# A change to a kernel

A Trainium2 kernel in Tile. Each change is traced through the code before it is run; then its result is given, and at the end why.

## The inputs

From the reference program:

~~~python
D_MODEL = 2048
BATCH = 1
SEQ = 256
DEPTH = 1
N_HEADS = 16
N_KV_HEADS = 4
HEAD_DIM = 128
ROPE_DIM = HEAD_DIM // 4
ROPE_THETA = 500000.0
IDX_HEADS = 16
IDX_DIM = 64
IDX_ROPE_DIM = IDX_DIM // 4
TOPK_MAX = 256
Q_BLOCK = 128
D_INNER = 2 * D_MODEL
SSM_HEAD_DIM = 64
SSM_HEADS = D_INNER // SSM_HEAD_DIM
SSM_GROUPS = 8
SSM_STATE = 128
CONV_WIDTH = 4
CHUNK = 128
CONV_CH = D_INNER + 2 * SSM_GROUPS * SSM_STATE
D_FF = 5504
LN_EPS = 1e-5
RMS_EPS = 1e-5
DEEPNORM_ALPHA = (2 * DEPTH) ** 0.25
DEEPNORM_BETA = (8 * DEPTH) ** -0.25
IN_WIDTHS = (N_HEADS * HEAD_DIM, N_KV_HEADS * HEAD_DIM, N_KV_HEADS * HEAD_DIM,
             IDX_HEADS * IDX_DIM, IDX_DIM, IDX_HEADS,
             D_INNER, CONV_CH, SSM_HEADS, 2 * D_MODEL)
W_IN_TOTAL = sum(IN_WIDTHS)
kernel_name = "hybrid_dsa_mamba2_macaron_deepnorm"
_first_inputs = setup_inputs
~~~

The reference program's inputs, by name, type and shape:

~~~text
x: float32 [1, 256, 2048]
ln1_g: float32 [1, 2048]
ln1_b: float32 [1, 2048]
ffn1_w_gu: float32 [1, 2048, 11008]
ffn1_w_down: float32 [1, 5504, 2048]
w_in: float32 [1, 2048, 18576]
conv_w: float32 [1, 4, 6144]
conv_b: float32 [1, 6144]
dt_bias: float32 [1, 64]
A_log: float32 [1, 64]
D_skip: float32 [1, 64]
ssm_norm_w: float32 [1, 4096]
w_o_attn: float32 [1, 2048, 2048]
w_o_ssm: float32 [1, 4096, 2048]
w_out: float32 [1, 2048, 2048]
ln2_g: float32 [1, 2048]
ln2_b: float32 [1, 2048]
ffn2_w_gu: float32 [1, 2048, 11008]
ffn2_w_down: float32 [1, 5504, 2048]
ln3_g: float32 [1, 2048]
ln3_b: float32 [1, 2048]
~~~

## The kernel

This version passes the check below. Parts that the changes do not touch are left out, as marked.

~~~python
import math
from contextlib import ExitStack
import numpy as np
import concourse.bass as bass
import concourse.tile as tile
from concourse import mybir
from concourse._compat import with_exitstack
F32 = mybir.dt.float32
FR = mybir.dt.float32r
I32 = mybir.dt.int32
AF = mybir.ActivationFunctionType
ALU = mybir.AluOpType
AX = mybir.AxisListType
P = 128
S = 256
NT = 2
D = 2048
DC = D // P
# ... lines 19 to 22 left out
NH = 64
N_HEADS = 16
N_KV = 4
IDX_HEADS = 16
N_TOP = 64
ALPHA = 2.0 ** 0.25
LN_EPS = 1e-5
RMS_EPS = 1e-5
NEG_CAUSAL = -2.0e38
NEG_TAKEN = -3.0e38
# ... lines 33 to 39 stand in the diff
B0 = XS0 + DI
C0 = B0 + 1024
DT0 = C0 + 1024
GA0 = DT0 + NH
GS0 = GA0 + D
def _r(a, n):
    return np.arange(a, a + n)
def _gu_cols():
    out = []
    for b in range(0, DFF, 256):
        n = min(256, DFF - b)
        out.append(np.concatenate([_r(b, n), _r(DFF + b, n)]))
# ... lines 52 to 54 left out
def _in_cols():
# ... lines 56 to 59 left out
    blocks["ga"] = [_r(GA0 + c, 512) for c in range(0, D, 512)]
    blocks["gs"] = [_r(GS0 + c, 512) for c in range(0, D, 512)]
    ssd = []
    for g in range(G):
        ssd.append(np.concatenate([_r(B0 + 128 * g, 128), _r(C0 + 128 * g, 128)]))
        ssd.append(_r(XS0 + 512 * g, 512))
        ssd.append(_r(Z0 + 512 * g, 512))
    blocks["ssd"] = ssd
    return blocks
IN_ORDER = ("att", "ga", "ssd", "gs")
def _chunks(nk, n, lead=False):
# ... lines 71 to 77 left out
def _offsets(cols, nk):
    offs, at = [], 0
# ... lines 80 to 84 left out
    def __init__(self, w, off, nk, n, act, done, name, start=None, lead=False):
        self.w, self.off, self.nk, self.n, self.act, self.done, self.name = w, off, nk, n, act, done, name
        self.start, self.lead = start, lead
@with_exitstack
def hybrid_layer(ctx: ExitStack, tc: tile.TileContext, A, out, dbg=None):
# ... lines 90 to 92 left out
    slots = ctx.enter_context(tc.tile_pool(name="slots", bufs=8))
    rawp = ctx.enter_context(tc.tile_pool(name="rawp", bufs=3))
    splitp = ctx.enter_context(tc.tile_pool(name="splitp", bufs=4))
    tmp = ctx.enter_context(tc.tile_pool(name="tmp", bufs=1))
    psg = ctx.enter_context(tc.tile_pool(name="psg", bufs=4, space=bass.MemoryType.PSUM))
    psa = ctx.enter_context(tc.tile_pool(name="psa", bufs=4, space=bass.MemoryType.PSUM))
    dram = ctx.enter_context(tc.tile_pool(name="dram", bufs=1, space=bass.MemoryType.DRAM))
    ctx.enter_context(tc.manual_schedule())
    uid = [0]
    def nm(s):
        uid[0] += 1
        return f"{s}_{uid[0]}"
    def slot(shape, dt=F32, name="slot"):
        return slots.tile(shape, dt, name=nm(name), tag="slot")
    def unit(i, shape=(P, 512), dt=F32):
        return tmp.tile(list(shape), dt, name=nm(f"u{i}"), tag=f"u{i}")
    def aux(shape=(P, 512)):
        return psa.tile(list(shape), F32, name=nm("aux"), tag="aux")
# ... lines 111 to 115 left out
    rows = consts.tile([P, 192], F32, name="rows")
    ident = cst[:, 0:128]
    tri = cst[:, 128:256]
    negT = cst[:, 256:384]
    lnp = par[:, 0:64].rearrange("p (k c) -> p k c", k=4)
    norm_w = par[:, 64:96]
# ... lines 122 to 129 stand in the diff
                try:
                    next(ch[0])
# ... lines 132 to 143 stand in the diff
            ck = pc["chunk"]
            raw = rawp.tile([P, CHUNK], F32, name=nm("raw"), tag="raw")
            nc.sync.dma_start(raw[:, :ck * n], bass.AP(tensor=job.w.tensor,
                                                       offset=job.w.offset + job.off + k0 * n * P,
# ... lines 148 to 164 stand in the diff
        for c0, cn in _chunks(job.nk, job.n, job.lead):
            for k0 in range(c0, c0 + cn, pk):
                pieces.append(dict(job=job, k0=k0, nk=min(pk, c0 + cn - k0), chunk=cn if k0 == c0 else 0))
        job.count = len(pieces) - job.first
    def begin(j):
        j.ps = [psg.tile([P, 512], F32, name=nm("ps"), tag="ps") for _ in range(NT)]
        if j.start:
            fast.append(j.start())
    def mm(i, tset):
        pc = pieces[i]
        j = pc["job"]
        for kk in range(pc["nk"]):
            kc = pc["k0"] + kk
            hi, lo = j.act(kc)
            st, sp = kc == 0, kc == j.nk - 1
            for t in tset:
                o = j.ps[t][:, :j.n]
                xh, xl = hi[:, t * P:(t + 1) * P], lo[:, t * P:(t + 1) * P]
                nc.tensor.matmul(o, xh, pc["hi"][:, kk, :], start=st, stop=False, skip_group_check=True)
                nc.tensor.matmul(o, xh, pc["lo"][:, kk, :], start=False, stop=False, skip_group_check=True)
# ... lines 185 to 191 stand in the diff
        for j in jobs_:
            if not skip:
                begin(j)
            run_pieces(j, skip, j.count)
            skip = 0
            j.done(j.ps)
    def rsqrt1(y, v):
        w = tmp.tile([P, 2], F32, name=nm("nw1"), tag="nw1", bufs=2)
        a = w[:, 0:1]
        nc.vector.tensor_scalar(y.bitcast(I32), v.bitcast(I32), 1, None, op0=ALU.logical_shift_right)
        nc.vector.tensor_scalar(y.bitcast(I32), y.bitcast(I32), -1.0, float(0x5F3759DF), op0=ALU.mult, op1=ALU.add)
        for _ in range(3):
            nc.vector.scalar_tensor_tensor(a, y, v, y, op0=ALU.mult, op1=ALU.mult)
            nc.vector.tensor_scalar(a, a, -0.5, 1.5, op0=ALU.mult, op1=ALU.add)
            nc.vector.tensor_mul(y, y, a)
    def ln_stats(stats, t):
        w = tmp.tile([P, 8], F32, name=nm("ve"), tag="ve", bufs=2)
        mv, var, rstd, nmr = w[:, 0:2], w[:, 2:3], w[:, 3:4], w[:, 4:5]
        nc.vector.bn_aggr(mv, stats[:, t])
        nc.vector.tensor_scalar(var, mv[:, 1:2], LN_EPS, None, op0=ALU.add)
        rsqrt1(rstd, var)
        nc.vector.scalar_tensor_tensor(nmr, mv[:, 0:1], -1.0, rstd, op0=ALU.mult, op1=ALU.mult)
# ... lines 214 to 220 stand in the diff
        def norm(t):
            jl.evac(t)
            rstd, nmr = ln_stats(stats, t)
            for c in range(4):
                cs = slice(c * 512, (c + 1) * 512)
                nc.scalar.activation(y[:, t, cs], y[:, t, cs], AF.Identity, bias=nmr, scale=rstd)
        def turn(c, t):
            pt = aux((P, 4, P))
            for k in range(4):
                nc.tensor.transpose(pt[:, k], y[:, t, (4 * c + k) * P:(4 * c + k + 1) * P], ident)
            f = unit(t, (P, 4, P))
            hi, lo = (v[:, 4 * c:4 * c + 4, t * P:(t + 1) * P] for v in (tiles["hi"], tiles["lo"]))
            for k in range(4):
                kc = 4 * c + k
                nc.vector.tensor_scalar(f[:, k], pt[:, k], lnp[:, 2 * which, kc:kc + 1],
                                        lnp[:, 2 * which + 1, kc:kc + 1], op0=ALU.mult, op1=ALU.add)
            nc.scalar.copy(hi, f)
            (nc.gpsimd if c else nc.vector).tensor_sub(lo, f, hi.bitcast(F32))
# ... lines 239 to 243 left out
        act["hi"] = tiles["hi"] = slot([P, DC, S], FR, "act_hi")
        act["lo"] = tiles["lo"] = slot([P, DC, S], FR, "act_lo")
# ... lines 246 to 248 left out
        f = jn.first
# ... lines 250 to 262 left out
        fast.append(rest())
        def store():
            for _ in range(5):
                yield
            gb = slot([P, 2, D], F32, "gb")
            r = A["lnrows"]
            nc.gpsimd.dma_start(gb, bass.AP(tensor=r.tensor, offset=r.offset + 2 * which * D,
                                            ap=[[0, P], [D, 2], [1, D]]))
            yield
            yield
            for t in range(NT):
                for cb in range(4):
                    cs = slice(cb * 512, (cb + 1) * 512)
                    nc.gpsimd.tensor_mul(y[:, t, cs], y[:, t, cs], gb[:, 0, cs])
# ... lines 277 to 283 stand in the diff
        r = {}
        def start():
            if cb == 0:
                fin["y"] = slot([P, NT, D], F32, "y")
                fin["stats"] = tmp.tile([P, NT, 4, 6], F32, name=nm("stats"), tag="stats")
            for t in range(NT):
                r[t] = unit(4 + t)
                nc.scalar.dma_start(r[t], res[t * P:(t + 1) * P, cs])
            yield
        def evac(t):
            yt = fin["y"][:, t, cs]
            nc.vector.scalar_tensor_tensor(yt, r[t], ALPHA, j.ps[t], op0=ALU.mult, op1=ALU.add)
            nc.vector.bn_stats(fin["stats"][:, t, cb, :], yt)
        def done(ps):
            def work():
                for t in range(NT):
                    evac(t)
                    yield
            fast.append(work())
        j.start, j.evac, j.done = start, evac, done
        return j
    def ffn(wgu, wdn, get_act, res):
        ht = {}
        fin = {}
        def h_tiles(q):
            if q not in ht:
                nk = min(16, FC - 16 * q)
                ht[q] = (slot([P, nk, S], FR, "h_hi"), slot([P, nk, S], FR, "h_lo"))
            return ht[q]
        def gu_done(b, w):
# ... lines 314 to 327 stand in the diff
                        for t in range(NT):
                            nc.tensor.transpose(pt[:, ff, t * P:(t + 1) * P], hs[t][:, ff * P:(ff + 1) * P], ident)
                    kc = 2 * b
# ... lines 331 to 336 stand in the diff
        def h_act(kc):
            hi, lo = ht[kc // 16]
            return hi[:, kc % 16], lo[:, kc % 16]
        jobs_ = []
        for b, (off, nk, n) in enumerate(_offsets(_gu_cols(), DC)):
            jobs_.append(Gemm(wgu, off, nk, n, get_act, gu_done(b, n // 2), "gu"))
        for b, (off, nk, n) in enumerate(_offsets(_plain_cols(D), FC)):
            jobs_.append(with_norm(Gemm(wdn, off, nk, n, h_act, None, "dn"), b, res, fin))
        return jobs_, fin
    act = {}
    def get_act(kc):
# ... lines 348 to 354 stand in the diff
        [("qi", 12, 4, 0), ("k", 0, 2, 256)],
        [("k", 2, 2, 0), ("v", 0, 2, 256)],
        [("v", 2, 2, 0), ("q", 0, 2, 256)],
        [("q", 2, 4, 0)],
        [("q", 6, 4, 0)],
        [("q", 10, 4, 0)],
        [("q", 14, 2, 0)],
    ]
    def rope(ev, t, off, nh, hd):
# ... lines 364 to 366 left out
        u = unit(2, (P, 2, 256))
        xv = ev[:, off:off + nh * hd].rearrange("p (h d) -> p h d", d=hd)
        a = u[:, 0, :nh * rot].rearrange("p (h d) -> p h d", d=rot)
        b = u[:, 1, :nh * rot].rearrange("p (h d) -> p h d", d=rot)
        bc = lambda v, n: v[:, None, :].to_broadcast([P, nh, n])
# ... lines 372 to 375 left out
    WIDTH = {"ki": 64, "wi": 16, "dt": 64, "qi": 64, "q": 128, "k": 128, "v": 128}
    def att_done(b):
        segs = ATT_SEGS[b]
        def first():
            mx["qT"] = slot([P, N_HEADS, S], F32, "qT")
            kv = slot([P, 4096], F32, "kv")
            at = slot([P, 320], F32, "tables")
# ... lines 383 to 390 left out
        def work(ps):
            evs = []
            spans = [(off, off + nh * WIDTH[k]) for k, _, nh, off in segs if k != "v"]
            c0, c1 = min(x[0] for x in spans), max(x[1] for x in spans)
            for t in range(NT):
                ev = unit(t)
# ... lines 397 to 402 left out
                        nc.vector.tensor_copy(sm["wi"][:, t], ps[t][:, off:off + 16])
# ... lines 404 to 413 left out
            for k, h0, nh, off in segs:
                if k == "ki":
# ... lines 416 to 420 left out
                    pt = aux((P, S))
# ... lines 422 to 425 left out
                elif k in ("q", "k", "qi"):
                    dst = mx[k + "T"]
                    h, ncol = (h0 // 2, nh // 2) if k == "qi" else (h0, nh)
                    for c in range(0, ncol, 2):
                        pt = aux((P, 2, S))
# ... lines 431 to 440 left out
        def f(ps):
            if b == 0:
                first()
            fast.append(work(ps))
        return f
    def dt_work():
        w = unit(6, (P, 4, 2 * NH))
        x_ = sm["dt"].rearrange("p t h -> p (t h)")
        e, s, s2, acc = (w[:, i] for i in range(4))
        ea = sm["ea"]
        nc.vector.scalar_tensor_tensor(e, x_, -1.0, x_, op0=ALU.mult, op1=ALU.min)
        nc.scalar.activation(e, e, AF.Exp)
        nc.scalar.activation(ea, rows[:, 64:128], AF.Exp)
        yield
        nc.vector.tensor_scalar(s2, e, 2.0, None, op0=ALU.add)
# ... lines 456 to 458 left out
        nc.vector.tensor_scalar(acc, s2, 2.0 / 19, 2.0 / 17, op0=ALU.mult, op1=ALU.add)
        yield
        for k in (15, 13, 11, 9, 7, 5, 3, 1):
            nc.vector.tensor_mul(acc, acc, s2)
            nc.vector.tensor_scalar(acc, acc, 2.0 / k, None, op0=ALU.add)
# ... lines 464 to 466 left out
        nc.vector.scalar_tensor_tensor(x_, x_, 0.0, acc, op0=ALU.max, op1=ALU.add)
        dta = w[:, 0].rearrange("p (t h) -> p t h", t=NT)
        for t in range(NT):
            nc.vector.scalar_tensor_tensor(dta[:, t], sm["dt"][:, t], -1.0, ea, op0=ALU.mult, op1=ALU.mult)
        yield
        pa = aux((P, 3, NH))
        for t in range(NT):
# ... lines 474 to 479 stand in the diff
        nc.vector.tensor_scalar(ea, ea, 0.25, None, op0=ALU.mult)
        nc.vector.tensor_scalar(x_, x_, 0.5, None, op0=ALU.mult)
        nc.vector.tensor_scalar(sm["dh"], rows[:, 128:192], 0.5, None, op0=ALU.mult)
        yield
        pt = aux((P, NT, P))
        for t in range(NT):
            nc.tensor.transpose(pt[:NH, t], sm["a"][:, t], ident)
        at = unit(6, (P, NT, P))
        nc.scalar.copy(at[:NH], pt[:NH])
        yield
        nc.scalar.dma_start(adr.rearrange("t h l -> h t l"), at[:NH])
    def indexer():
        sc = mx["sc"] = unit(4, (P, NT, S))
        am = mx["am"] = unit(5, (P, NT, S))
        low = mx["low"]
        for t in range(NT):
            nk = (t + 1) * P
            nh = 512 // nk
            for h0 in range(0, IDX_HEADS, 2 * nh):
                lgs = [aux((P, nh, nk)) for _ in range(2)]
                for j in range(nh):
                    for o in range(2):
# ... lines 502 to 519 stand in the diff
            nc.vector.tensor_scalar(fill, low, -1.0, -NEG_CAUSAL, op0=ALU.add, op1=ALU.mult)
            nc.vector.tensor_mul(sc[:, t, dg], sc[:, t, dg], low)
            nc.vector.tensor_add(sc[:, t, dg], sc[:, t, dg], fill)
            yield
            for i in range(N_TOP // 8):
                m8 = tmp.tile([P, 8], F32, name=nm("m8"), tag="m8", bufs=2)
# ... lines 526 to 530 left out
            nc.vector.tensor_mul(am[:, t, dg], am[:, t, dg], low)
            nc.vector.tensor_scalar(am[:, t, :nk], am[:, t, :nk], -1.0, -MASKED, op0=ALU.add, op1=ALU.mult)
            yield
    def attention():
        mx["at_hi"] = slot([P, N_HEADS, S], FR, "at_hi")
        mx["at_lo"] = slot([P, N_HEADS, S], FR, "at_lo")
        todo = [(kv, t) for kv in range(N_KV) for t in range(NT)]
        live, n = [], 0
        while todo or live:
            if todo and n % 5 == 0:
                live.append(attend(*todo.pop(0)))
            n += 1
            for u in list(live):
                try:
                    next(u)
                except StopIteration:
                    live.remove(u)
            yield
    def attend(kv, t):
        scale = P ** -0.5
        nk = (t + 1) * P
        nh = 512 // nk
        ts_ = slice(t * P, nk)
        st = tmp.tile([P, 3, 4], F32, name=nm("st"), tag="st", bufs=2)
# ... lines 555 to 561 left out
        for j0, sp in sps:
# ... lines 563 to 565 left out
            pr += [p_[:, j] for j in range(nh)]
            if j0 + nh < 4:
                yield
        nc.vector.tensor_scalar(st[:, 0], st[:, 0], -scale, None, op0=ALU.mult)
        yield
        for j in range(4):
            nc.scalar.activation(pr[j], pr[j], AF.Exp, bias=st[:, 0, j:j + 1], scale=scale,
                                 accum_out=st[:, 1, j:j + 1])
        yield
        nc.vector.reciprocal(st[:, 2], st[:, 1])
        for j in range(4):
            nc.vector.tensor_scalar(pr[j], pr[j], st[:, 2, j:j + 1], None, op0=ALU.mult)
        yield
        pv, pend = None, []
        for c in range(t + 1):
            pt = aux((P, 4, P))
            for j in range(4):
                nc.tensor.transpose(pt[:, j], pr[j][:, c * P:(c + 1) * P], ident)
            pT = unit(4 - c, (P, 4, P))
            nc.scalar.copy(pT, pt)
            pend.append(pT)
            if c:
                pv = aux((P, 4, P))
                nc.tensor.matmul(pv, mx["V"][:, 0, kv * P:(kv + 1) * P], pend[0], start=True, stop=False)
            yield
        if pv is None:
            pv = aux((P, 4, P))
        nc.tensor.matmul(pv, mx["V"][:, t, kv * P:(kv + 1) * P], pend[t], start=t == 0, stop=True)
# ... lines 594 to 606 stand in the diff
        def work(ps):
            for t in range(NT):
                m = mx["ga"][:, t, cb * 512:(cb + 1) * 512]
                nc.vector.scalar_tensor_tensor(m, m, 1.0, ps[t], op0=ALU.add, op1=ALU.mult)
                yield
        return lambda ps: fast.append(work(ps))
    def os_done(cb):
        cs = slice(cb * 512, (cb + 1) * 512)
        def work(ps):
            if cb == 0:
# ... lines 617 to 697 stand in the diff
        hs = slice(8 * g, 8 * g + 8)
# ... lines 699 to 814 stand in the diff
        def f(kc):
            if name == "s":
                return mx["s_hi", kc // 16][:, kc % 16], mx["s_lo", kc // 16][:, kc % 16]
            return mx[name + "_hi"][:, kc], mx[name + "_lo"][:, kc]
        return f
    ic = _in_cols()
    gin = {k: [(A["in_" + k], o) for o in _offsets(ic[k], DC)] for k in IN_ORDER}
    def in_jobs(key, done, sel=slice(None)):
        return [Gemm(w, o[0], o[1], o[2], get_act, done(i), key) for i, (w, o) in list(enumerate(gin[key]))[sel]]
    def ssd_done(i):
        return (bc_done, x_done, z_done)[i % 3](i // 3)
    x = A["x"]
    scr1 = dram.tile([S, D], F32, name="scr1")
    scr2 = dram.tile([S, D], F32, name="scr2")
# ... lines 829 to 836 stand in the diff
    j_os = plain(A["os"], from_mx("s"), DI // P, os_done)
    fin2 = {}
    j_ow = plain(A["ow"], from_mx("m"), DC, lambda cb: None)
    for cb, j in enumerate(j_ow):
        with_norm(j, cb, scr1, fin2)
    f2, fin3 = ffn(A["gu2"], A["dn2"], get_act, scr2)
    f1[0].lead = True
    for js in (f1, j_att, j_ga, j_s0, j_oa, j_s1, j_gs, j_os, j_ow, f2):
# ... lines 845 to 847 left out
    xr = slot([P, DC, S], F32, "xr")
    act["hi"] = slot([P, DC, S], FR, "x_hi")
    act["lo"] = slot([P, DC, S], FR, "x_lo")
    for q in range(8):
        ks = slice(2 * q, 2 * q + 2)
        nc.sync.dma_start(xr[:, ks], A["xT"][:, ks])
# ... lines 854 to 860 stand in the diff
    def run_to_norm(js):
        run(js[:-1])
        begin(js[-1])
        run_pieces(js[-1], 0, js[-1].count - 2)
    run_to_norm(f1)
    boundary(f1[-1], j_att[0], fin1, 0, scr1)
    run(j_att[1:])
    run(j_ga)
    run(j_s0)
    run(j_oa)
# ... lines 871 to 876 stand in the diff
    run(f2[1:-1])
    jl = f2[-1]
    begin(jl)
    gb = slot([P, 2, D], F32, "gb")
# ... lines 881 to 887 stand in the diff
        jl.evac(t)
        rstd, nmr = ln_stats(fin3["stats"], t)
        for cb in range(4):
            cs = slice(cb * 512, (cb + 1) * 512)
            yt = y[:, t, cs]
            nc.scalar.activation(yt, yt, AF.Identity, bias=nmr, scale=rstd)
            nc.vector.tensor_mul(yt, yt, gb[:, 0, cs])
            (nc.gpsimd if cb % 2 else nc.vector).tensor_add(yt, yt, gb[:, 1, cs])
            nc.sync.dma_start(out[t * P:(t + 1) * P, cs], yt)
    for t in range(NT):
        for i in range(len(pieces) - 4, len(pieces)):
            mm(i, [t])
        finish(t)
def pack(w, cols, lead=False):
    nk = w.shape[0] // P
    out = []
    for b, c in enumerate(cols):
# ... lines 905 to 907 left out
def _consts():
# ... lines 909 to 914 left out
    for at, rot in ((512, 32), (640, 16)):
        inv = (1.0 / (500000.0 ** (np.arange(0, rot, 2, dtype=np.float32) / np.float32(rot)))).astype(np.float32)
        ang = np.arange(S, dtype=np.float32)[:, None] * inv[None, :]
        cs, sn = np.cos(ang).astype(np.float32), np.sin(ang).astype(np.float32)
# ... lines 919 to 944 left out
def kernel(**inputs):
# ... lines 946 to 948 left out
    arrays, args = {}, {}
    for name, a in layout(inputs).items():
        arrays[f"in_{name}_dram"] = a
        args[name] = nc.dram_tensor(f"in_{name}_dram", a.shape, mybir.dt.from_np(a.dtype), kind="ExternalInput").ap()
# ... lines 953 to 957 left out
~~~

## The check

Each version is built for the chip and then run in the instruction-level simulator with its race detector on. The run must end, and the outputs must be finite and agree with the reference within bounds. A version can fail by a data race, a semaphore race, a deadlock, NaN or inf, wrong values, a read of memory that it has not written, or a refusal by the build. The simulator fills memory that was never written with NaN and refuses most reads of bytes that still belong to an earlier tile. Tile gives a tile its slot at its first write; tiles of one tag take their slots in the order in which the code first writes them, while other ready work may be reordered; a deadlock over slots is found when the kernel is built.

## Change 1, to the kernel above

~~~diff
--- before.py
+++ after.py
@@ -33,7 +33,6 @@
 MASKED = -1.0e30
 CHUNK = 2048
 PIECE = 1024
-LOOK = 3
 Q0, K0, V0, QI0, KI0, WI0 = 0, 2048, 2560, 3072, 4096, 4160
 Z0 = 4176
 XS0 = Z0 + DI
@@ -122,8 +121,8 @@
     conv_w = par[:, 96:288].rearrange("p (c j) -> p c j", j=4)
     conv_b = par[:, 288:336]
     pieces = []
-    state = {"split": 0}
-    fast, slow = [], []
+    state = {"hi": 0, "lo": 0}
+    fast, slow, side = [], [], []
     def step():
         for ch in (fast, slow):
             while ch:
@@ -132,12 +131,17 @@
                     break
                 except StopIteration:
                     ch.pop(0)
+        for g in list(side):
+            try:
+                next(g)
+            except StopIteration:
+                side.remove(g)
     def drain(ch):
         while ch:
             for _ in ch[0]:
                 pass
             ch.pop(0)
-    def split_piece(i):
+    def high(i):
         pc = pieces[i]
         job, k0, nk, n = pc["job"], pc["k0"], pc["nk"], pc["job"].n
         if pc["chunk"]:
@@ -148,17 +152,23 @@
                                                        ap=[[ck * n, P], [1, ck * n]]))
             state["raw"], state["raw_k0"] = raw, k0
         a = (k0 - state["raw_k0"]) * n
-        src = state["raw"][:, a:a + nk * n]
+        pc["src"] = state["raw"][:, a:a + nk * n]
         hi = splitp.tile([P, PIECE], FR, name=nm("hi"), tag="hi")
+        nc.scalar.copy(hi[:, :nk * n], pc["src"])
+        pc["hi"] = hi[:, :nk * n].rearrange("p (k n) -> p k n", n=n)
+    def low_(i):
+        pc = pieces[i]
+        n, nk = pc["job"].n, pc["nk"]
         lo = splitp.tile([P, PIECE], FR, name=nm("lo"), tag="lo")
-        nc.scalar.copy(hi[:, :nk * n], src)
-        nc.vector.tensor_sub(lo[:, :nk * n], src, hi[:, :nk * n].bitcast(F32))
-        pc["hi"] = hi[:, :nk * n].rearrange("p (k n) -> p k n", n=n)
         pc["lo"] = lo[:, :nk * n].rearrange("p (k n) -> p k n", n=n)
-    def split_to(i):
-        while state["split"] <= min(len(pieces) - 1, i):
-            split_piece(state["split"])
-            state["split"] += 1
+        nc.vector.tensor_sub(pc["lo"], pc["src"].rearrange("p (k n) -> p k n", n=n), pc["hi"].bitcast(F32))
+    def split_to(ih, il):
+        while state["hi"] <= min(len(pieces) - 1, ih):
+            high(state["hi"])
+            state["hi"] += 1
+        while state["lo"] <= min(len(pieces) - 1, il):
+            low_(state["lo"])
+            state["lo"] += 1
     def add_job(job):
         pk = PIECE // job.n
         job.first = len(pieces)
@@ -185,7 +195,7 @@
                 nc.tensor.matmul(o, xl, pc["hi"][:, kk, :], start=False, stop=sp, skip_group_check=True)
     def run_pieces(j, a, b):
         for i in range(j.first + a, j.first + b):
-            split_to(i + (LOOK if i > j.first + 2 or not a else LOOK - 1))
+            split_to(i + 3, i + 2)
             step()
             mm(i, range(NT))
     def run(jobs_, skip=0):
@@ -214,7 +224,7 @@
         return rstd, nmr
     def boundary(jl, jn, fin, which, scratch):
         n = jl.first + jl.count
-        split_to(n + 1)
+        split_to(n + 1, n + 1)
         drain(fast)
         y, stats = fin["y"], fin["stats"]
         tiles = {}
@@ -277,7 +287,7 @@
                     nc.gpsimd.tensor_add(y[:, t, cs], y[:, t, cs], gb[:, 1, cs])
                     yield
                 nc.gpsimd.dma_start(scratch[t * P:(t + 1) * P, :], y[:, t, :])
-        slow.append(store())
+        side.append(store())
         run([jn], skip=2)
     def with_norm(j, cb, res, fin):
         cs = slice(cb * 512, (cb + 1) * 512)
@@ -314,14 +324,13 @@
             def f(ps):
                 nf = w // P
                 def work():
-                    hs = []
+                    hs = [unit(t, (P, 256)) for t in range(NT)]
                     for t in range(NT):
-                        s_ = unit(t, (P, 256))
-                        nc.scalar.activation(s_[:, :w], ps[t][:, :w], AF.Silu)
-                        h = unit(2 + t, (P, 256))
-                        nc.vector.scalar_tensor_tensor(h[:, :w], s_[:, :w], 0.5, ps[t][:, w:2 * w], op0=ALU.mult,
-                                                       op1=ALU.mult)
-                        hs.append(h)
+                        nc.scalar.activation(hs[t][:, :w], ps[t][:, :w], AF.Silu)
+                    yield
+                    for t in range(NT):
+                        nc.vector.scalar_tensor_tensor(hs[t][:, :w], hs[t][:, :w], 0.5, ps[t][:, w:2 * w],
+                                                       op0=ALU.mult, op1=ALU.mult)
                     yield
                     pt = aux((P, 2, S))
                     for ff in range(nf):
@@ -331,6 +340,7 @@
                     hi, lo = h_tiles(kc // 16)
                     k_ = slice(kc % 16, kc % 16 + nf)
                     nc.scalar.copy(hi[:, k_], pt[:, :nf])
+                    yield
                     nc.vector.tensor_sub(lo[:, k_], pt[:, :nf], hi[:, k_].bitcast(F32))
                 fast.append(work())
             return f
@@ -348,7 +358,7 @@
         return act["hi"][:, kc], act["lo"][:, kc]
     mx = {}
     sm = {n: consts.tile(sh, F32, name="sm_" + n) for n, sh in dict(
-        wi=[P, NT, IDX_HEADS], dt=[P, NT, NH], a=[P, NT, NH], wx=[P, NH], ea=[P, NH], dh=[P, NH]).items()}
+        wi=[P, NT, IDX_HEADS], dt=[P, NT, NH], a=[P, NT, NH], wx=[P, NH], ea=[P, NH], dh=[P, NH], na=[P, NT, NH]).items()}
     ATT_SEGS = [
         [("ki", 0, 1, 0), ("wi", 0, 1, 64), ("dt", 0, 1, 80), ("qi", 0, 4, 144)],
         [("qi", 4, 8, 0)],
@@ -474,6 +484,7 @@
             nc.tensor.matmul(pa[:, t], tri, dta[:, t], start=True, stop=True)
         nc.tensor.matmul(pa[:, 2], tri[:, 127:128].to_broadcast([P, P]), dta[:, 0], start=True, stop=True)
         nc.scalar.copy(sm["a"], pa[:, 0:2])
+        nc.scalar.mul(sm["na"], pa[:, 0:2], -1.0)
         nc.vector.tensor_sub(sm["wx"], pa[:, 2], sm["a"][:, 0])
         nc.scalar.activation(sm["wx"], sm["wx"], AF.Exp)
         nc.scalar.activation(ea, sm["a"][:, 1], AF.Exp)
@@ -502,18 +513,21 @@
                         hp = slice(64 * o, 64 * o + 64)
                         nc.tensor.matmul(lgs[o][:, j], mx["qiT"][hp, h0 // 2 + j, t * P:(t + 1) * P],
                                          mx["kiT"][hp, :nk], start=True, stop=True)
+                rs = [unit((3, 6)[o], (P, nh, nk)) for o in range(2)]
                 for o in range(2):
-                    r = unit((3, 6)[o], (P, nh, nk))
-                    nc.scalar.activation(r, lgs[o], AF.Relu, scale=64 ** -0.5 * IDX_HEADS ** -0.5)
+                    nc.scalar.activation(rs[o], lgs[o], AF.Relu, scale=64 ** -0.5 * IDX_HEADS ** -0.5)
+                yield
+                for o in range(2):
                     for j in range(nh):
                         h = h0 + 2 * j + o
                         w = sm["wi"][:, t, h:h + 1]
                         if h == 0:
-                            nc.vector.tensor_scalar(sc[:, t, :nk], r[:, j], w, None, op0=ALU.mult)
+                            nc.vector.tensor_scalar(sc[:, t, :nk], rs[o][:, j], w, None, op0=ALU.mult)
                         else:
-                            nc.vector.scalar_tensor_tensor(sc[:, t, :nk], r[:, j], w, sc[:, t, :nk], op0=ALU.mult,
-                                                           op1=ALU.add)
-                    yield
+                            nc.vector.scalar_tensor_tensor(sc[:, t, :nk], rs[o][:, j], w, sc[:, t, :nk],
+                                                           op0=ALU.mult, op1=ALU.add)
+                    if o == 0:
+                        yield
             dg = slice(t * P, nk)
             row = sc[:, t, :nk]
             fill = unit(6, (P, P))
@@ -594,13 +608,21 @@
         yield
         hi, lo = mx["at_hi"][:, 4 * kv:4 * kv + 4, ts_], mx["at_lo"][:, 4 * kv:4 * kv + 4, ts_]
         nc.scalar.copy(hi, pv)
+        yield
         nc.vector.tensor_sub(lo, pv, hi.bitcast(F32))
-    def gate_done(key, cb):
+    def ga_done(cb):
         def work(ps):
             if cb == 0:
-                mx[key] = slot([P, NT, D], F32, key)
-            for t in range(NT):
-                nc.scalar.activation(mx[key][:, t, cb * 512:(cb + 1) * 512], ps[t], AF.Tanh, scale=0.5)
+                mx["ga"] = slot([P, NT, D], F32, "ga")
+            for t in range(NT):
+                nc.scalar.activation(mx["ga"][:, t, cb * 512:(cb + 1) * 512], ps[t], AF.Tanh, scale=0.5)
+                yield
+        return lambda ps: fast.append(work(ps))
+    def gs_done(cb):
+        def work(ps):
+            mx["gs", cb] = [unit((2, 0, 4, 6)[cb] + t) for t in range(NT)]
+            for t in range(NT):
+                nc.scalar.activation(mx["gs", cb][t], ps[t], AF.Tanh, scale=0.5)
                 yield
         return lambda ps: fast.append(work(ps))
     def oa_done(cb):
@@ -617,81 +639,76 @@
                 mx["m_hi"] = slot([P, DC, S], FR, "m_hi")
                 mx["m_lo"] = slot([P, DC, S], FR, "m_lo")
             for t in range(NT):
-                m, g = mx["ga"][:, t, cs], mx["gs"][:, t, cs]
+                g = mx["gs", cb][t]
                 nc.vector.scalar_tensor_tensor(g, g, 1.0, ps[t], op0=ALU.add, op1=ALU.mult)
-                (nc.gpsimd if t == 0 else nc.vector).tensor_add(m, m, g)
-                yield
+            yield
+            for t in range(NT):
+                m = mx["ga"][:, t, cs]
+                (nc.gpsimd if t == 0 else nc.vector).tensor_add(m, m, mx["gs", cb][t])
+            yield
+            low = None
             for c in range(4 * cb, 4 * cb + 4, 2):
                 pt = aux((P, 2, S))
                 for i in range(2):
                     for t in range(NT):
                         nc.tensor.transpose(pt[:, i, t * P:(t + 1) * P],
                                             mx["ga"][:, t, (c + i) * P:(c + i + 1) * P], ident)
+                if low:
+                    low()
                 hi, lo = mx["m_hi"][:, c:c + 2], mx["m_lo"][:, c:c + 2]
                 nc.scalar.mul(hi, pt, 0.5)
-                nc.vector.scalar_tensor_tensor(lo, pt, 0.5, hi.bitcast(F32), op0=ALU.mult, op1=ALU.subtract)
-                yield
+                low = lambda lo=lo, pt=pt, hi=hi: nc.vector.scalar_tensor_tensor(
+                    lo, pt, 0.5, hi.bitcast(F32), op0=ALU.mult, op1=ALU.subtract)
+                yield
+            low()
         return lambda ps: fast.append(work(ps))
     zz = {}
     bct = {}
-    def conv2(pt, cts, dst):
-        a = unit(2, (P, 2, S))
+    def conv_steps(evs, c0, cts, dst, a):
+        pt = aux((P, 2, S))
+        for i in range(2):
+            for t in range(NT):
+                nc.tensor.transpose(pt[:, i, t * P:(t + 1) * P], evs[t][:, (c0 + i) * P:(c0 + i + 1) * P], ident)
         for i, ct in enumerate(cts):
             nc.scalar.activation(a[:, i], pt[:, i], AF.Identity, bias=conv_b[:, ct:ct + 1],
                                  scale=conv_w[:, ct, 3:4])
-        for i, ct in enumerate(cts):
-            for j in (2, 1, 0):
-                d = 3 - j
-                nc.vector.scalar_tensor_tensor(a[:, i, d:], pt[:, i, :S - d], conv_w[:, ct, j:j + 1], a[:, i, d:],
-                                               op0=ALU.mult, op1=ALU.add)
-            if i == 0:
-                yield
+        yield
+        for n, (j, i) in enumerate(((2, 0), (2, 1), (1, 0), (1, 1), (0, 0), (0, 1))):
+            d, ct = 3 - j, cts[i]
+            nc.vector.scalar_tensor_tensor(a[:, i, d:], pt[:, i, :S - d], conv_w[:, ct, j:j + 1], a[:, i, d:],
+                                           op0=ALU.mult, op1=ALU.add)
+            if n == 2:
+                yield
+        yield
         nc.scalar.activation(dst, a, AF.Tanh, scale=0.5)
         yield
         nc.vector.scalar_tensor_tensor(dst, dst, 1.0, a, op0=ALU.add, op1=ALU.mult)
-    def ssd_evac(ps, n):
-        evs = []
-        for t in range(NT):
-            ev = unit(t)
-            nc.scalar.copy(ev[:, :n], ps[t][:, :n])
-            evs.append(ev)
-        return evs
-    def to_channels(evs, c0):
-        pt = aux((P, 2, S))
-        for i in range(2):
-            for t in range(NT):
-                nc.tensor.transpose(pt[:, i, t * P:(t + 1) * P], evs[t][:, (c0 + i) * P:(c0 + i + 1) * P], ident)
-        return pt
+        yield
     def bc_done(g):
         def work(ps):
             if "ssd" not in mx:
                 mx["ssd"] = slot([P, 8, 512], F32, "ssd")
-            evs = ssd_evac(ps, 256)
+            ev = unit(3, (P, NT, 256))
+            for t in range(NT):
+                nc.scalar.copy(ev[:, t], ps[t][:, :256])
             bct[g] = mx["ssd"][:, 6 + g % 2].rearrange("p (c s) -> p c s", c=2)
             yield
-            pt = to_channels(evs, 0)
-            yield from conv2(pt, (32 + g, 40 + g), bct[g])
+            yield from conv_steps([ev[:, t] for t in range(NT)], 0, (32 + g, 40 + g), bct[g], unit(2, (P, 2, S)))
         return lambda ps: fast.append(work(ps))
     def x_done(g):
-        def work(ps):
-            evs = ssd_evac(ps, 512)
-            slow.append(ssd(g, evs))
-            yield
-        return lambda ps: fast.append(work(ps))
+        return lambda ps: side.append(ssd(g, ps))
     def z_done(g):
         def work(ps):
             zz[g] = mx["ssd"][:, 4:6]
             for t in range(NT):
                 nc.scalar.activation(zz[g][:, t], ps[t], AF.Tanh, scale=0.5)
+            yield
+            for t in range(NT):
                 nc.vector.scalar_tensor_tensor(zz[g][:, t], zz[g][:, t], 1.0, ps[t], op0=ALU.add, op1=ALU.mult)
                 yield
         return lambda ps: fast.append(work(ps))
-    def ssd(g, evs):
+    def ssd(g, ps):
         half = g // 4
-        if g % 4 == 0:
-            mx["s_hi", half] = slot([P, 16, S], FR, "s_hi")
-            mx["s_lo", half] = slot([P, 16, S], FR, "s_lo")
-        s_hi, s_lo = mx["s_hi", half], mx["s_lo", half]
         buf = mx["ssd"]
         xs = buf[:, 0:2].rearrange("p a (c s) -> p (a c) s", s=S)
         dec = buf[:, 2:4].rearrange("p a (h l) -> p (a h) l", l=P)
@@ -699,116 +716,117 @@
         h8 = lambda v: v.rearrange("p (h d) -> p h d", d=64)
         bc8 = lambda v: v[:, :, None].to_broadcast([P, 8, 64])
         tsl = [slice(t * P, (t + 1) * P) for t in range(NT)]
+        bT, cT = bct[g][:, 0], bct[g][:, 1]
         v = {}
+        def evac():
+            if g % 4 == 0:
+                mx["s_hi", half] = slot([P, 16, S], FR, "s_hi")
+                mx["s_lo", half] = slot([P, 16, S], FR, "s_lo")
+            v["ev"] = [unit(t) for t in range(NT)]
+            for t in range(NT):
+                nc.scalar.copy(v["ev"][t], ps[t])
+        def conv(q):
+            if q not in v:
+                v[q] = conv_steps(v["ev"], 2 * q, (4 * g + 2 * q, 4 * g + 2 * q + 1), xs[:, 2 * q:2 * q + 2],
+                                  unit(2 + q, (P, 2, S)))
+            next(v[q])
         def decay_load(t):
             nc.scalar.dma_start(dec, bass.AP(tensor=adr.tensor, offset=adr.offset + (t * NH + 8 * g) * P,
                                              ap=[[0, P], [P, 8], [1, P]]))
+        def decay_mask():
+            nc.gpsimd.tensor_add(dec, dec, negT[:, None, :].to_broadcast([P, 8, P]))
+        def decay_exp(t, q):
+            for j in range(4 * q, 4 * q + 4):
+                nc.scalar.activation(dec[:, j], dec[:, j], AF.Exp, bias=sm["na"][:, t, 8 * g + j:8 * g + j + 1])
         def heads(t):
             px = aux()
             for c in range(4):
                 nc.tensor.transpose(px[:, c * P:(c + 1) * P], xs[:, c, tsl[t]], ident)
-            v["xdt"], v["xd"] = unit(3), unit(4)
-            nc.vector.tensor_mul(h8(v["xdt"]), h8(px), bc8(sm["dt"][:, t, hs]))
-            nc.scalar.copy(v["xd"], px)
-            small = tmp.tile([P, 2, P], F32, name=nm("cb"), tag="k1")
+            v["xdt", t], v["xd", t] = unit(t), unit(4 + t)
+            nc.vector.tensor_mul(h8(v["xdt", t]), h8(px), bc8(sm["dt"][:, t, hs]))
+            nc.scalar.copy(v["xd", t], px)
+        def skip(t):
+            nc.gpsimd.tensor_mul(h8(v["xd", t]), h8(v["xd", t]), bc8(sm["dh"][:, hs]))
+        def cross(t):
             pcb = aux((P, 2, P))
             nc.tensor.matmul(pcb[:, 0], bT[:, tsl[t]], cT[:, tsl[t]], start=True, stop=True)
             if t == 0:
+                v["small"] = tmp.tile([P, 2, P], F32, name=nm("cb"), tag="k1")
                 nc.tensor.transpose(pcb[:, 1], bT[:, 0:P], ident)
-                v["btok"] = small[:, 1]
-                nc.scalar.copy(small[:, 1], pcb[:, 1])
-            v["cb"] = small[:, 0]
-            nc.scalar.mul(v["cb"], pcb[:, 0], 0.25)
-        def seg(t, q):
-            for j in range(4 * q, 4 * q + 4):
-                nc.vector.scalar_tensor_tensor(dec[:, j], dec[:, j], sm["a"][:, t, 8 * g + j:8 * g + j + 1], negT,
-                                               op0=ALU.subtract, op1=ALU.add)
-        def expo(q):
-            nc.scalar.activation(dec[:, 4 * q:4 * q + 4], dec[:, 4 * q:4 * q + 4], AF.Exp)
-        def mix(q):
-            dq = dec[:, 4 * q:4 * q + 4]
-            nc.gpsimd.tensor_mul(dq, dq, v["cb"][:, None, :].to_broadcast([P, 4, P]))
-        def diag():
-            py = aux()
+                nc.scalar.copy(v["small"][:, 1], pcb[:, 1])
+            nc.scalar.mul(v["small"][:, t], pcb[:, 0], 0.25)
+        def weigh():
+            v["xw"] = unit(6)
+            nc.gpsimd.tensor_mul(h8(v["xw"]), h8(v["xdt", 0]), bc8(sm["wx"][:, hs]))
+        def mix(t):
+            nc.gpsimd.tensor_mul(dec, dec, v["small"][:, t, None, :].to_broadcast([P, 8, P]))
+        def to_state():
+            pst = aux()
+            nc.tensor.matmul(pst, v["small"][:, 1], v["xw"], start=True, stop=True)
+            v["st"] = unit(7)
+            nc.scalar.copy(v["st"], pst)
+        def diag(t):
+            v["py"] = aux()
             for h in range(8):
-                nc.tensor.matmul(py[:, h * 64:(h + 1) * 64], dec[:, h], v["xdt"][:, h * 64:(h + 1) * 64], start=True,
-                                 stop=True, skip_group_check=True)
-            v["y"] = unit(6)
-            nc.vector.tensor_add(v["y"], py, v["xd"])
+                nc.tensor.matmul(v["py"][:, h * 64:(h + 1) * 64], dec[:, h], v["xdt", t][:, h * 64:(h + 1) * 64],
+                                 start=True, stop=True, skip_group_check=True)
+        def add_diag(t):
+            nc.vector.tensor_add(v["xd", t], v["py"], v["xd", t])
+        def from_state():
+            po = aux()
+            nc.tensor.matmul(po, cT[:, tsl[1]], v["st"], start=True, stop=True)
+            v["yo"] = unit(6)
+            nc.vector.tensor_mul(h8(v["yo"]), h8(po), bc8(sm["ea"][:, hs]))
+        def add_state():
+            nc.gpsimd.tensor_add(v["xd", 1], v["xd", 1], v["yo"])
+        def gate(t):
+            nc.gpsimd.tensor_mul(v["xd", t], v["xd", t], zz[g][:, t])
+        def square(t):
+            v["rs"] = tmp.tile([P, 4], F32, name=nm("rs"), tag="rs", bufs=2)
+            nc.scalar.activation(unit(6), v["xd", t], AF.Square, accum_out=v["rs"][:, 0:1])
         def rms():
-            rs = tmp.tile([P, 2], F32, name=nm("rs"), tag="rs", bufs=2)
-            nc.scalar.activation(unit(5), v["y"], AF.Square, accum_out=rs[:, 0:1])
-            nc.vector.tensor_scalar(rs[:, 0:1], rs[:, 0:1], 1.0 / (4 * 512), RMS_EPS, op0=ALU.mult, op1=ALU.add)
-            rsqrt1(rs[:, 1:2], rs[:, 0:1])
-            nc.vector.tensor_scalar(v["y"], v["y"], rs[:, 1:2], 0.5, op0=ALU.mult, op1=ALU.mult)
-        def put(t):
-            pt = aux((P, 4, P))
+            x_, y, a = (v["rs"][:, i:i + 1] for i in range(3))
+            nc.vector.tensor_scalar(x_, x_, 1.0 / (4 * 512), RMS_EPS, op0=ALU.mult, op1=ALU.add)
+            nc.vector.tensor_scalar(y.bitcast(I32), x_.bitcast(I32), 1, None, op0=ALU.logical_shift_right)
+            nc.vector.tensor_scalar(y.bitcast(I32), y.bitcast(I32), -1.0, float(0x5F3759DF), op0=ALU.mult,
+                                    op1=ALU.add)
+            for it in range(3):
+                nc.gpsimd.tensor_mul(a, y, y)
+                nc.gpsimd.tensor_mul(a, a, x_)
+                nc.gpsimd.tensor_scalar(a, a, -0.5, 1.5, op0=ALU.mult, op1=ALU.add)
+                nc.gpsimd.tensor_mul(y, y, a)
+            nc.gpsimd.tensor_scalar(y, y, 0.5, None, op0=ALU.mult)
+            v["r"] = y
+        def normed(t):
+            nc.scalar.mul(v["xd", t], v["xd", t], v["r"])
+        def put_hi(t):
+            v["yt"] = aux((P, 4, P))
             for c in range(4):
-                nc.tensor.transpose(pt[:, c], v["y"][:, c * P:(c + 1) * P], ident)
+                nc.tensor.transpose(v["yt"][:, c], v["xd", t][:, c * P:(c + 1) * P], ident)
+            for c in range(4):
+                nc.scalar.activation(mx["s_hi", half][:, 4 * (g % 4) + c, tsl[t]], v["yt"][:, c], AF.Identity,
+                                     scale=norm_w[:, 4 * g + c:4 * g + c + 1])
+        def put_lo(t):
             for c in range(4):
                 k = 4 * (g % 4) + c
-                nw = norm_w[:, 4 * g + c:4 * g + c + 1]
-                nc.scalar.activation(s_hi[:, k, tsl[t]], pt[:, c], AF.Identity, scale=nw)
-                nc.vector.scalar_tensor_tensor(s_lo[:, k, tsl[t]], pt[:, c], nw, s_hi[:, k, tsl[t]].bitcast(F32),
+                nc.vector.scalar_tensor_tensor(mx["s_lo", half][:, k, tsl[t]], v["yt"][:, c],
+                                               norm_w[:, 4 * g + c:4 * g + c + 1],
+                                               mx["s_hi", half][:, k, tsl[t]].bitcast(F32),
                                                op0=ALU.mult, op1=ALU.subtract)
-        decay_load(0)
-        for q in range(2):
-            pt = to_channels(evs, 2 * q)
-            yield from conv2(pt, (4 * g + 2 * q, 4 * g + 2 * q + 1), xs[:, 2 * q:2 * q + 2])
-        bT, cT = bct[g][:, 0], bct[g][:, 1]
-        yield
-        heads(0)
-        nc.gpsimd.tensor_mul(h8(v["xd"]), h8(v["xd"]), bc8(sm["dh"][:, hs]))
-        xw = unit(5)
-        nc.gpsimd.tensor_mul(h8(xw), h8(v["xdt"]), bc8(sm["wx"][:, hs]))
-        seg(0, 0)
-        expo(0)
-        yield
-        seg(0, 1)
-        expo(1)
-        mix(0)
-        yield
-        mix(1)
-        pst = aux()
-        nc.tensor.matmul(pst, v["btok"], xw, start=True, stop=True)
-        st = unit(7)
-        nc.scalar.copy(st, pst)
-        yield
-        diag()
-        yield
-        while g not in zz:
-            yield
-        nc.gpsimd.tensor_mul(v["y"], v["y"], zz[g][:, 0])
-        decay_load(1)
-        y0 = v["y"]
-        heads(1)
-        nc.gpsimd.tensor_mul(h8(v["xd"]), h8(v["xd"]), bc8(sm["dh"][:, hs]))
-        yield
-        v["y"] = y0
-        rms()
-        yield
-        put(0)
-        seg(1, 0)
-        expo(0)
-        yield
-        seg(1, 1)
-        expo(1)
-        mix(0)
-        po = aux()
-        nc.tensor.matmul(po, cT[:, tsl[1]], st, start=True, stop=True)
-        yield
-        mix(1)
-        yo = unit(5)
-        nc.vector.tensor_mul(h8(yo), h8(po), bc8(sm["ea"][:, hs]))
-        yield
-        diag()
-        nc.vector.tensor_add(v["y"], v["y"], yo)
-        yield
-        nc.gpsimd.tensor_mul(v["y"], v["y"], zz[g][:, 1])
-        yield
-        rms()
-        yield
-        put(1)
+        plan = (
+            (0, evac), (1, decay_load, 0), (1, conv, 0), (2, conv, 0), (2, conv, 1), (3, conv, 0), (3, conv, 1),
+            (3, decay_mask), (4, conv, 0), (4, conv, 1), (5, conv, 0), (5, decay_exp, 0, 0), (5, conv, 1),
+            (6, conv, 1), (7, decay_exp, 0, 1), (8, heads, 0), (8, cross, 0), (9, mix, 0), (9, heads, 1),
+            (9, weigh), (10, skip, 0), (11, to_state), (11, diag, 0), (12, add_diag, 0), (12, cross, 1),
+            (12, decay_load, 1), (13, gate, 0), (14, square, 0), (14, decay_mask), (15, rms), (15, decay_exp, 1, 0),
+            (16, decay_exp, 1, 1), (17, mix, 1), (17, from_state), (18, normed, 0), (18, skip, 1), (19, put_hi, 0),
+            (20, put_lo, 0), (20, diag, 1), (21, add_diag, 1), (22, add_state), (22, gate, 1), (23, square, 1),
+            (24, rms), (26, normed, 1), (27, put_hi, 1), (28, put_lo, 1))
+        for n in range(29):
+            for at, f, *args in plan:
+                if at == n:
+                    f(*args)
+            yield
     def plain(w, key_act, nk, done):
         return [Gemm(w, off, k, n, key_act, done(i), "w") for i, (off, k, n) in enumerate(_offsets(_plain_cols(D), nk))]
     def from_mx(name):
@@ -829,8 +847,8 @@
     adr = dram.tile([NT, NH, P], F32, name="adr")
     f1, fin1 = ffn(A["gu1"], A["dn1"], get_act, x)
     j_att = in_jobs("att", att_done)
-    j_ga = in_jobs("ga", lambda cb: gate_done("ga", cb))
-    j_gs = in_jobs("gs", lambda cb: gate_done("gs", cb))
+    j_ga = in_jobs("ga", ga_done)
+    j_gs = in_jobs("gs", gs_done)
     j_s0 = in_jobs("ssd", ssd_done, slice(0, 12))
     j_s1 = in_jobs("ssd", ssd_done, slice(12, 24))
     j_oa = plain(A["oa"], from_mx("at"), DC, oa_done)
@@ -854,7 +872,7 @@
         nc.scalar.copy(act["hi"][:, ks], xr[:, ks])
         nc.vector.tensor_sub(act["lo"][:, ks], xr[:, ks], act["hi"][:, ks].bitcast(F32))
         if q < 3:
-            split_to(q)
+            split_to(q, q)
     nc.scalar.dma_start(par, A["par"])
     r = A["rows"]
     nc.scalar.dma_start(rows, bass.AP(tensor=r.tensor, offset=r.offset, ap=[[0, P], [1, 192]]))
@@ -871,6 +889,7 @@
     run(j_s1)
     run(j_gs)
     drain(slow)
+    drain(side)
     run(j_os)
     run_to_norm(j_ow)
     boundary(j_ow[-1], f2[0], fin2, 1, scr2)
@@ -881,7 +900,7 @@
     r = A["lnrows"]
     nc.scalar.dma_start(gb, bass.AP(tensor=r.tensor, offset=r.offset + 4 * D, ap=[[0, P], [D, 2], [1, D]]))
     run_pieces(jl, 0, jl.count - 4)
-    split_to(len(pieces))
+    split_to(len(pieces), len(pieces))
     drain(fast)
     y = fin3["y"]
     def finish(t):
~~~

### Trace

1. Hunks, in order.
- `LOOK` is removed. `state` gets "hi" and "lo", and a third list `side` is added. `step()` advances every `side` generator once, after one step each of `fast` and `slow`.
- `split_piece` becomes `high` (raw DMA, ScalarE copy, tag hi) and `low_` (VectorE subtract, tag lo). `run_pieces` calls `split_to(i + 3, i + 2)`, `boundary` calls `(n+1, n+1)`, and `store()` goes to `side`.
- The ffn `work` uses units 0 and 1 in place, with more yields. `sm` gains `na` [P,2,64], written in `dt_work`.
- `indexer` batches its relu into `rs` (u3, u6). `attend` gets a yield before its last subtract.
- `ga` keeps its slot. `gs` moves into units (2,3), (0,1), (4,5), (6,7). `os_done` is reordered with `low`.
- `conv_steps`, `bc_done` (ev in u3, a in u2), `x_done` to `side`, `z_done`, and `ssd` as a 29-step plan.
- Call sites, and `drain(side)` before `j_os`.

2. Split rings. Tag hi has 4 buffers. At piece i, `high(i+3)` needs the buffer of i-1, whose `mm` stands earlier in the code. Tag lo reaches i+2. At the boundary, n-2 to n+1 are live: four, which fits. `raw` has 3 buffers of two pieces each, and `low_` lags by one piece, so at most two raws are pinned in program order.

3. After a boundary the first trip is i = n+2: `split_to(n+5, n+4)`. The old code stopped at n+4. The hi buffer for n+5 is that of n+1. Does `mm(n+1)` precede it? `run([jn], skip=2)` skips pieces 0 and 1, so they belong to `boundary`, in lines 250 to 262, which are left out. If they are issued in the body, the ScalarE copy only waits. If part sat in `rest()`, the copy would wait on later ScalarE work. This stays open, and the printed lines show no cycle.

4. Piece counts. n=256 gives 4 pieces and n=512 gives 8. One group is bc 4, x 8, z 8 = 20 pieces. `ssd(g)` starts at the first z piece (step 0). z is done at step 8, `bc(g+1)` at step 12, and `ssd(g+1)` starts at step 20. Plans overlap as k+20 beside k, for k = 0..8, with the older one first in `list(side)`.

5. Units over the plan, by step.
- u0: ev 0-2, xdt0 8-11. u1: ev 0-2, xdt1 9-20. The next group writes u1 at its step 0, which is step 20 here, after `(20, diag, 1)` in the same `step()`. In code order that is closed.
- u2: conv 1-5, bc 13-17. u3: conv 2-6, bc ev 12-13.
- u4: 8-19, next at 28. u5: 9-27, next at 29.
- u6: xw 9-11, square 14, yo 17-22, square 23. u7: 11-17.
No two lifetimes cross.

6. `conv_steps` has five yields. conv 0 is called at 1,2,3,4,5 and conv 1 at 2,3,4,5,6, so `next` never raises StopIteration. The heads at 8 and 9 follow the last write of xs at 6.

7. `dec`: load 1, mask 3, exp 5 and 7, mix 9, diag 11; load 12, mask 14, exp 15 and 16, mix 17, diag 20; the next load is step 21. The value is exp(a_l + negT + na), and `na` is -a from `nc.scalar.mul(sm["na"], pa[:, 0:2], -1.0)`. This equals the old subtraction.

8. `small`: [:,1] holds btok from 8 and is read by `to_state` at 11. `cross(1)` overwrites it at 12 and `mix(1)` reads it at 17. [:,0] is read at 9. Correct.

9. zz: is it written before `gate(0)` at 13? `fast` is empty at 8, since bc ran from -8 to about -2. Tanh comes at 8 and the multiplies at 9 and 10. The next zz write is at 28, after gate 1 at 22. `bct` alternates 6 and 7, and cT is last read at 17.

10. aux has 4 buffers. Lifetimes: conv pt 1-3 and 2-4, py 11-12, yt 19-20, py 20-21, yt 27-28, bc pt 13-15. At most about three are live.

11. GpSimd operands. Every new gpsimd line names `dec`, `xd`, `zz`, `rs`, `yo` or `small`, all in SBUF, and PSUM reads stay on ScalarE, VectorE and TensorE. The [P,1] chain in `rms` stays within one partition, and so within one Q7 core, across Pool instructions. PSUM writes are matmuls and transposes only.

12. gs units against `ssd(7)`. gs cb0 is done at ssd step 16 (u2, u3 free since 6), cb1 at 24 (u1 free since 20), cb2 at 32 (u4, u5 free since 27), cb3 later still. Reads come in `os_done`; `with_norm` takes u4 and u5 only afterwards. Side generators end at step 28 or so, and gs lasts to 40, so `drain(side)` finds nothing left.

13. m for `j_ow`: os work 3 runs at ow pieces 0 to 4. Its `low()` for chunk 14 comes at piece 4, and `mm` reads kc 12 to 15 at pieces 6 and 7. `lo=lo...` defaults bind early, so no late-binding error.

14. Slots. The s_hi and s_lo first write is `put_hi` at 19, about s0 piece 31. Live then: act 2, ga, ssd, at 2, plus s 2 = 8, provided q and kv are finished. Removing the gs slot only relieves the ring. With half 1, at is free: 7 or 8.

15. Attention beside `ssd(0)`. Formerly ssd queued behind attention in `slow`; now it starts at s0 piece 12, 44 pieces after att ends. Attends start at n = 0..35 and last about ten steps, so the tail ends near 45 to 50. pT uses `unit(4 - c)`, that is u3 for c=1, about n=42, and ssd writes u3 at about 46. A pT written inside conv's u3 lifetime would make ScalarE wait on its own later tanh. The start of attention and the units of `p_` are in lines left out. By the estimate, pT falls just before. Open and narrow.

16. Space, bytes per partition. slots 8×16384=131072; raw 24576; split 32768; units 16384; total 204800. Consts: 1536 (cst up to 384 columns) + 1344 + 768 + sm 1920 = 5568, plus na 512 = 6080. Small tmp tags (k1 1024, stats 192, nw1, ve, m8, st, rs about 384) = 1600. The sum is 212480 against about 212,800 (about 208 KiB). It fits by a few hundred bytes, if cst and par are no wider than the printed slices.

17. ffn: silu and product are in place in u0 and u1, with transposes after. Its steps fit in 8 pieces. The indexer still has two yields per block, and the last u6 read precedes `fill`. `store` in `side` starts on the same steps, as `slow` has nothing ahead of it at the first boundary.

18. Weighing. No printed line breaks order, value or bounds. The riskiest new access is xdt1 in u1 against the next group's evac, closed by `(20, diag, 1)` running first in `list(side)`. What remains is a slot deadlock from the attention overlap or at n+5, and thin space. A pass is the likelier outcome.

Verdict before the run: it passes the check (chance of passing: 66 in 100).

### Result

The version passed the check.

## Why change 1 passed

A near version deadlocked:

~~~text
DeadlockException: Deadlock detected!
Tile gs_2082_13123 (needed by I-13124, InstActivation from kernel.py::618) is waiting for a slot of tag 'slot' of pool 'slots' (bufs=8); all of that tag's slots are held by act_hi_796_4973, act_lo_797_4974, ga_1184_7124, s_hi_1316_7941, s_hi_1754_10915, s_lo_1317_7942, s_lo_1755_10916, ssd_1290_7783.
Tile raw_2102_13276 (needed by I-13277, InstDMACopy from kernel.py::150) is waiting for a slot of tag 'raw' of pool 'rawp' (bufs=3); all of that tag's slots are held by raw_2083_13141, raw_2090_13183, raw_2097_13239.
If the tiles on a line above must be live at the same time, raise bufs= for their tag or give some of them another tag.
[cut]
~~~

From that version to this one:

~~~diff
--- before.py
+++ after.py
@@ -611,10 +611,17 @@
         yield
         nc.vector.tensor_sub(lo, pv, hi.bitcast(F32))
-    def gate_done(key, cb):
+    def ga_done(cb):
         def work(ps):
             if cb == 0:
-                mx[key] = slot([P, NT, D], F32, key)
-            for t in range(NT):
-                nc.scalar.activation(mx[key][:, t, cb * 512:(cb + 1) * 512], ps[t], AF.Tanh, scale=0.5)
+                mx["ga"] = slot([P, NT, D], F32, "ga")
+            for t in range(NT):
+                nc.scalar.activation(mx["ga"][:, t, cb * 512:(cb + 1) * 512], ps[t], AF.Tanh, scale=0.5)
+                yield
+        return lambda ps: fast.append(work(ps))
+    def gs_done(cb):
+        def work(ps):
+            mx["gs", cb] = [unit((2, 0, 4, 6)[cb] + t) for t in range(NT)]
+            for t in range(NT):
+                nc.scalar.activation(mx["gs", cb][t], ps[t], AF.Tanh, scale=0.5)
                 yield
         return lambda ps: fast.append(work(ps))
@@ -633,10 +640,10 @@
                 mx["m_lo"] = slot([P, DC, S], FR, "m_lo")
             for t in range(NT):
-                g = mx["gs"][:, t, cs]
+                g = mx["gs", cb][t]
                 nc.vector.scalar_tensor_tensor(g, g, 1.0, ps[t], op0=ALU.add, op1=ALU.mult)
             yield
             for t in range(NT):
                 m = mx["ga"][:, t, cs]
-                (nc.gpsimd if t == 0 else nc.vector).tensor_add(m, m, mx["gs"][:, t, cs])
+                (nc.gpsimd if t == 0 else nc.vector).tensor_add(m, m, mx["gs", cb][t])
             yield
             low = None
@@ -841,6 +848,6 @@
     f1, fin1 = ffn(A["gu1"], A["dn1"], get_act, x)
     j_att = in_jobs("att", att_done)
-    j_ga = in_jobs("ga", lambda cb: gate_done("ga", cb))
-    j_gs = in_jobs("gs", lambda cb: gate_done("gs", cb))
+    j_ga = in_jobs("ga", ga_done)
+    j_gs = in_jobs("gs", gs_done)
     j_s0 = in_jobs("ssd", ssd_done, slice(0, 12))
     j_s1 = in_jobs("ssd", ssd_done, slice(12, 24))
~~~

The tightest place is the `slot` ring at the first gate write of `j_gs`. Eight tiles are live there: act_hi, act_lo, ga, ssd and the four s_hi/s_lo halves.

`ssd(7)` starts with the first z piece. Eight z pieces and eight `gs` pieces put the first gate Tanh at plan step 16, but `(20, diag, 1)` still reads `dec` and `(22, gate, 1)` reads `zz`, both in the ssd tile.

The near version allocated gs there with `mx[key] = slot(...)`, a ninth tile. The message shows that Tanh, an `InstActivation`, waiting while exactly those eight are held. Likely chain (the message names no pair): under `tc.manual_schedule()` ScalarE issues its instructions in the order written, so later splits and plan work stay behind the Tanh. The ssd tile is never released, and the raw DMA runs out of its three buffers.

This version writes `mx["gs", cb] = [unit((2, 0, 4, 6)[cb] + t) for t in range(NT)]`. Units 2 and 3 are free since step 6. Blocks 1, 2 and 3 arrive at steps 24, 32 and 40, after u1 (20), u5 (27) and u6 (23) are last used. The deciding rule, eight buffers for the tag, comes from the code and the message.

On a chip. No chip run of this version is shown, and a pass in the simulator leaves that open.

The trace in hindsight. Step 12 decided it: the gs units against `ssd(7)`, with 16, 24, 32 and 40 all recounting correctly. The trace did not see that a gs slot would have deadlocked here.
Step 14, "7 or 8": the count is 8, as the near message lists. It also puts the first write of `s_lo` in `put_hi` at 19; `put_hi` writes only `s_hi`, and `s_lo` is first written by `put_lo` at 20.
Step 11, "Every new gpsimd line names `dec`, `xd`, `zz`, `rs`, `yo` or `small`": `weigh` names `xw`, `xdt` and `sm["wx"]`, and `os_done` adds `mx["gs", cb][t]`; all are in SBUF. The same step lists TensorE among the readers of PSUM: by the Trainium skill's PSUM page TensorE cannot read PSUM, and no printed line asks it to.
Steps 3, 15 and 16 rested on left-out lines or an estimate. The pass settles them for this build: no slot cycle at n+5 or from attention, and the space fits.

To carry over. When a change stretches a pipeline that reads a shared tile, count the live tiles of that tag at the next first write and check that neither the last read releasing a slot nor the work it depends on stands behind that write on an engine kept in the order written, as every engine is here under `tc.manual_schedule()`.
